# A change to a kernel

A Trainium2 kernel in Tile for eight cores. Each change is traced through the code before it is run; then its result is given, and at the end why.

## The inputs

From the reference program:

~~~python
D_MODEL = 1024
BATCH = 1
SEQ = 128
DEPTH = 2
DEC_BATCH = 1
DEC_SEQ = 256
PAST_LEN = 128
GRID_W = 64
MIX_WIDTH = D_MODEL
GM_HEADS = 4
GM_HEAD_DIM = 64
GM_WIDTH = GM_HEADS * GM_HEAD_DIM
CHUNK = 128
HY_WIDTH = MIX_WIDTH // 4
HY_ORDER = 2
HY_SHORT = 3
HY_EMB_DIM = 33
HY_FILTER_HIDDEN = 64
HY_DECAY_TARGET = 1e-2
HY_DECAY_PCT_SHORT = 0.3
HY_DECAY_PCT_LONG = 1.5
MLA_NOPE = 64
MLA_ROPE = 32
MLA_V = 64
MLA_WIDTH = MIX_WIDTH - GM_WIDTH - HY_WIDTH
MLA_HEADS = MLA_WIDTH // MLA_V
MLA_Q_LORA = D_MODEL // 4
MLA_KV_LORA = D_MODEL // 8
ROPE_THETA = 10000.0
Q_BLOCK = 128
SPLIT_SIZES = (GM_WIDTH, GM_WIDTH, 3 * HY_WIDTH, MLA_Q_LORA, MLA_KV_LORA, MLA_ROPE)
SPLIT_POINTS = tuple(int(s) for s in np.cumsum(SPLIT_SIZES)[:-1])
IN_COLS = sum(SPLIT_SIZES)
MOE_GROUPS = 4
MOE_EXPERTS_PER_GROUP = 8
MOE_N_EXPERTS = MOE_GROUPS * MOE_EXPERTS_PER_GROUP
MOE_TOP_K = 2
MOE_D_EXPERT = 256
ALPHA = (2.0 * DEPTH) ** 0.25
BETA = (8.0 * DEPTH) ** -0.25
LN_EPS = 1e-5
~~~

## The kernel

This version passes the check below. Parts that the changes do not touch are left out, as marked.

~~~python
import math
import ml_dtypes
import numpy as np
import concourse.bass as bass
from concourse import mybir
F32 = mybir.dt.float32
BF = mybir.dt.bfloat16
ALU = mybir.AluOpType
ACT = mybir.ActivationFunctionType
AX = mybir.AxisListType
G8 = [list(range(8))]
ALL = ("core_a", "core_b", "hbm")
HALF = ("core_a", "core_b")
ALPHA = 4.0 ** 0.25
SCALE = 1.0 / math.sqrt(96.0)
MAGIC = 12582912.0
def input_shard_spec():
    return {
        "x_prompt": (None, ALL, None),
        "x_sample": (None, ALL, None),
        "gm_ln_g": (None, ALL),
        "gm_ln_b": (None, ALL),
        "gm_ws": (None, HALF, None, None),
        "gm_bs": (None, HALF, None),
        "hy_bias": (None, None, ALL),
        "mla_wuq": (None, None, ALL),
# ... lines 27 to 31 left out
def _tables():
    def cs(L):
        n = np.arange(L)
        om = (np.arange(L) + 0.5) * np.pi / L
        a = np.outer(n, om)
        return np.cos(a), np.sin(a)
    def tiles(m):
        k = m.shape[0] // 128
        return m.reshape(k, 128, m.shape[1]).transpose(1, 0, 2).reshape(128, -1)
# ... lines 41 to 45 left out
    def feats(L):
        t = np.linspace(0.0, 1.0, L)[:, None]
        w = 2.0 * math.pi * np.arange(L)[:, None] / L
        f = np.linspace(1e-4, 15, 16)[None]
        return np.concatenate([t, np.cos(f * w), -np.sin(f * w)], -1)
# ... lines 51 to 60 left out
    row = np.repeat(np.arange(4), 64)
    col = np.tile(np.arange(64), 4)
# ... lines 63 to 72 left out
    cg = np.repeat(np.cos(ang), 2, axis=1)
    for j, m in enumerate((cg, sg)):
        cst[:, :, 960 + 64 * j : 1024 + 64 * j] = m.reshape(2, 128, 32).transpose(1, 0, 2).reshape(128, 64)
    return packed, cst.astype(np.float32)
def kernel(tc, ins, outs):
    nc = tc.nc
    t_pack, t_cst = [nc.inline_tensor(a, name=f"tab{i}") for i, a in enumerate(_tables())]
    import contextlib
    with contextlib.ExitStack() as es:
        cp = es.enter_context(tc.sbuf_pool(name="cp", bufs=1))
# ... lines 83 to 85 left out
        def C(shape, dt, name):
            return cp.tile(shape, dt, name=name, tag=name)
        def W(shape, dt, name, bufs=1):
            return wp.tile(shape, dt, name=name, tag=name, bufs=bufs)
        def PS(shape=(128, 512), dt=F32):
            return pp.tile(list(shape), dt, name="ps", tag="ps")
        def mm(out, lhsT, rhs, start, stop):
            return nc.tensor.matmul(out, lhsT, rhs, start=start, stop=stop)
        def xchg(out, in_, **kw):
            with tc.collective(replica_groups=G8, shared_outs=[out], sems=1) as cc:
                inc = cc.remote_dma_broadcast_einops(out, in_, remote_sem=cc.sems[0], **kw)
                cc.wait_inc(cc.sems[0], inc, acquire=[out])
        def xchgs(outs_, ins_, **kw):
            with tc.collective(replica_groups=G8, shared_outs=list(outs_), sems=len(outs_)) as cc:
                incs = [cc.remote_dma_broadcast_einops(o, i, remote_sem=q, **kw) for o, i, q in zip(outs_, ins_, cc.sems)]
                for o, inc, q in zip(outs_, incs, cc.sems):
                    cc.wait_inc(q, inc, acquire=[o])
        TRIPS = ((0, 2), (2, 4), (4, 8))
        class Gathered:
            def __init__(self, nm, h):
                t = W([128, 3072], BF, nm)
                self.v = [t[:, 384 * a : 384 * b].rearrange("p (r f) -> p r f", r=8) for a, b in TRIPS]
                xchgs(self.v, [h[:, a:b].rearrange("p d t -> p (d t)") for a, b in TRIPS], repeat="R p f -> S p R f")
            def tiles(self, k0, k1):
                for v, (a, b) in zip(self.v, TRIPS):
                    if a <= k0 and k1 <= b:
                        return v.rearrange("p r (d t) -> p d r t", t=48)[:, k0 - a : k1 - a]
        def after(inst, *deps):
            for d in deps:
                if d is not None:
                    tc.add_manual_dep(
                        inst.ins,
                        d.ins.name,
                        mybir.DependencyInfo(mybir.DependencyClass.Sync, mybir.DependencyReason.DATA),
                        reason="pace",
                    )
        V, S, P, T = nc.vector, nc.scalar, nc.gpsimd, nc.tensor
        ld = nc.sync.dma_start
        ld2 = nc.scalar.dma_start
        ld3 = nc.gpsimd.dma_start
        SET_EXP, SET_GELU, SET_SILU = "natural_log_exp_and_others", "gelu_apprx_tanh_and_others", "silu_and_others"
        table = nc.scalar.preload_act_table_set
        crow = C([16, 128], BF, "crow")
        ld(out=crow[0:8, :], in_=ins["c_ctx"].rearrange("(k p) -> k p", p=128))
        ld3(out=crow[8:16, :], in_=ins["c"].rearrange("o (k p) -> (o k) p", p=128))
        pk = C([128, 2688], BF, "pk")
        ld2(out=pk[:, 0:128], in_=t_pack[:, 0:128])
        xrow = C([48, 1024], BF, "xrow")
        ld2(out=xrow[0:16, :], in_=ins["x_prompt"][0])
        ld2(out=xrow[16:48, :], in_=ins["x_sample"][0])
        pid = nc.sync.partition_id()
        table(SET_SILU)
        wm_n = [0]
        def load_wm(l, c0, dep=None):
            t = W([128, 8, 256], BF, "wm", bufs=2)
            i = ld(out=t[:], in_=ins["w_mod"][l, :, c0].rearrange("(k p) c -> p k c", p=128))
            after(i, dep)
            return t
        wmA = load_wm(0, bass.ds(pid * 256, 256))
        vecs = C([88, 128], BF, "vecs")
        cs = C([16, 128], F32, "cs")
        S.activation(cs[:], crow[:], ACT.Silu)
        table(SET_EXP)
        bmr = C([98, 128], BF, "bmr")
        ld(out=bmr[0:96, :], in_=ins["b_mod"].rearrange("l (k p) -> (l k) p", p=128))
        for i, nm in enumerate(["ln_in_g", "ln_in_b"]):
            ld(out=vecs[8 * i : 8 * i + 8, :], in_=ins[nm].rearrange("(k p) -> k p", p=128))
        for i, nm in enumerate(["ln1_g", "ln1_b", "ln2_g"]):
            ld3(out=vecs[16 + 16 * i : 32 + 16 * i, :], in_=ins[nm].rearrange("l (k p) -> (l k) p", p=128))
        ld3(out=vecs[84:85, :].rearrange("o (l i) -> o l i", l=2), in_=ins["hy_f_b1"].rearrange("(o l) i -> o l i", o=1))
        ld3(out=vecs[85:86, :].rearrange("o (l i) -> o l i", l=2), in_=ins["hy_f_b2"].rearrange("(o l) i -> o l i", o=1))
        ld3(out=vecs[86:88, :].rearrange("j (l i) -> j l i", l=2), in_=ins["hy_f_freq"].rearrange("l j i -> j l i"))
        cst = C([128, 1088], F32, "cst")
        zt, eyef, rope = cst[0:33, 0:384], cst[:, 384:512], cst[:, 512:768]
        rtc = cst[:, 960:1024].rearrange("p (t c) -> p t c", t=2)
        rts = cst[:, 1024:1088].rearrange("p (t i two) -> p t i two", t=2, two=2)
        dec = cst[:, 768:960].rearrange("p (t d c) -> p t d c", t=3, d=2)
        wi = {}
        def load_win(l, parts_, dep=None):
            if l not in wi:
                wi[l] = W([128, 8, 608], BF, "wi")
            t = wi[l]
            v = ins["w_in"][l].rearrange("(k p) n -> p k n", p=128)
            for n in parts_:
                if n < 2:
                    i = ld(out=t[:, 4 * n : 4 * n + 4, 0:416], in_=v[:, 4 * n : 4 * n + 4, 1280:1696])
                else:
                    c0 = (256 + pid * 32, 256 + (pid + 1 - 2 * (pid % 2)) * 32, pid * 32, 512 + pid * 32, 768 + pid * 32, 1024 + pid * 32)[n - 2]
                    i = ld(out=t[:, :, 352 + 32 * n : 384 + 32 * n], in_=v[:, :, bass.ds(c0, 32)])
                after(i, dep)
        load_win(0, (0,))
        w1 = C([33, 2, 64], BF, "w1")
        ld(out=w1[:], in_=ins["hy_f_w1"].rearrange("l i o -> i l o"))
        ld(out=cst[0:33, 0:384], in_=t_cst[0, 0:33, 0:384])
        ld3(out=vecs[64:80, :], in_=ins["ln2_b"].rearrange("l (k p) -> (l k) p", p=128))
        ld3(out=vecs[80:84, :], in_=ins["mla_gq"].rearrange("l (k p) -> (l k) p", p=128))
        idb = pk[:, 0:128]
        cSv = pk[:, 128:640].rearrange("p (k f) -> p k f", k=2)
        sSv = pk[:, 640:1152].rearrange("p (k f) -> p k f", k=2)
        icS = pk[:, 1152:1664].rearrange("p (k f) -> p k f", k=2)
        isS = pk[:, 1664:2176].rearrange("p (k f) -> p k f", k=2)
        cPv, sPv, icP, isP = [pk[:, 2176 + 128 * j : 2304 + 128 * j] for j in range(4)]
        onesD = C([128, 128], BF, "onesD")
        V.memset(onesD[:], 1.0 / 1024.0)
# ... lines 190 to 199 left out
        def rsq(a):
            S.activation(a, a, ACT.Ln)
            S.activation(a, a, ACT.Exp, scale=-0.5)
        def ln_half(t, tb, j):
            h = slice(4 * j, 4 * j + 4)
            S.activation(tb[:, h, 48:96], t[:, h], ACT.Square)
            V.tensor_copy(tb[:, h, 0:48], t[:, h])
        def ln_new():
            return W([128, 8, 96], BF, "tb")
        MIX = {mybir.EngineType.PE, mybir.EngineType.DVE, mybir.EngineType.Activation}
# ... lines 210 to 215 left out
        for d in range(8):
            T.transpose(psx[:, d * 64 : d * 64 + 48], xrow[:, d * 128 : d * 128 + 128], idb[0:48, 0:48])
        psc = PS((128, 1024), BF)
        for j in range(2):
            T.transpose(psc[:, 16 * j : 16 * j + 16], chl[:, j], idb[0:16, 0:16])
        sc4 = C([128, 8, 4], BF, "sc4")
        V.tensor_copy(sc4[:], psc[:, 0:32].rearrange("p (c k) -> p k c", c=4))
# ... lines 223 to 226 left out
        ln_half(x0, tb, 1)
        got = []
        def modmm(wts, out, n):
            ps = PS()
            pv = ps[:, 0 : n * 4].rearrange("p (i c) -> p i c", c=4)
            for i in range(n):
                w = wts[i // 2]
                for k in range(8):
                    mm(pv[:, i, :], w[:, k, (i % 2) * 128 : (i % 2) * 128 + 128], sc4[:, k, :], k == 0, k == 7)
            hi = W([128, n, 2], F32, f"modhi{n}")
            got.append(V.tensor_copy(hi[:], pv[:, :, 0:2]))
            return V.tensor_tensor(out, pv[:, :, 2:4], hi[:], ALU.add)
        mod = {l: C([128, 6, 8, 2], F32, f"mod{l}") for l in range(2)}
        mA = C([128, 2, 2], F32, "mA")
        modmm([wmA], mA[:], 2)
        load_win(0, (1, 2, 3, 4), got[0])
        w2 = C([128, 64], BF, "w2")
        ld(out=w2[:], in_=ins["hy_f_w2"].rearrange("l i o -> (l i) o"))
        vcv = C([8, 96], BF, "vcv")
        after(ld(out=vcv[0:6, :].rearrange("r (q c) -> r q c", q=3), in_=ins["hy_conv_w"].rearrange("l j (q c) -> (l j) q c", c=256)[:, :, bass.ds(pid * 32, 32)]), got[0])
        after(ld(out=vcv[6:8, :].rearrange("r (q c) -> r q c", q=3), in_=ins["hy_conv_b"].rearrange("l (q c) -> l q c", c=256)[:, :, bass.ds(pid * 32, 32)]), got[0])
        ld2(out=bmr[96:98, :], in_=ins["gm_bs"].rearrange("l o q -> (l o) q"))
        gA = C([128, 8, 4], F32, "gA")
        xchg(gA[:], mA[:].rearrange("p a b -> p (a b)"), repeat="R p f -> S p R f")
        def bc8(ap):
            return ap.unsqueeze(1).to_broadcast([128, 8, 48])
        def ln_part(t, tb, hs):
            S.activation(tb[:, hs, 48:96], t, ACT.Square)
            V.tensor_copy(tb[:, hs, 0:48], t)
        def ln_stats(t, tb):
            ps = PS()
            for d in range(8):
                mm(ps[:, 0:96], onesD[:], tb[:, d, :], d == 0, d == 7)
            var = W([128, 48], F32, "var")
# ... lines 261 to 265 left out
            for j in range(2):
                hs = slice(4 * j, 4 * j + 4)
                V.tensor_tensor(dm[:, hs], t[:, hs], ps[:, 0:48].unsqueeze(1).to_broadcast([128, 4, 48]), ALU.subtract)
            return dm, var
        vT = C([128, 96], F32, "vT")
        bmT = C([128, 98], F32, "bmT")
        psv = PS((128, 1024), BF)
        T.transpose(psv[:, 128:224], bmr[0:96, :], idb[0:96, 0:96])
        T.transpose(psv[:, 0:64], vecs[0:64, :], idb[0:64, 0:64])
        V.tensor_copy(bmT[:, 0:96], psv[:, 128:224])
        V.tensor_copy(vT[:, 0:64], psv[:, 0:64])
        bsc = bmT[:, 0:96].rearrange("p (g x) -> p g x", x=24)[:, :, 8:16]
        V.tensor_scalar(bsc, bsc, 1.0, None, ALU.add)
        dv = ln_stats(x0, tb)
        vTa = C([128, 80], F32, "vTa")
        def vec(nm, l, t=vT):
            base = {"in_g": 0, "in_b": 8, "ln1_g": 16, "ln1_b": 32, "ln2_g": 48, "ln2_b": 64}[nm] + 8 * l
            return t[:, base : base + 8]
        def addbias(l, v0, nv, src):
            V.tensor_tensor(
                mod[l][:, v0 : v0 + nv].rearrange("p v d c -> p (v d) c"),
                src,
                bmT[:, 48 * l + 8 * v0 : 48 * l + 8 * (v0 + nv)].unsqueeze(2).to_broadcast([128, 8 * nv, 2]),
                ALU.add,
            )
        def expand(dst, src2, eng):
            i = eng.tensor_copy(dst[:, :, 0:16], src2[:, :, 0:1].to_broadcast([128, 8, 16]))
            eng.tensor_copy(dst[:, :, 16:48], src2[:, :, 1:2].to_broadcast([128, 8, 32]))
            return i
        def lnmod(l, vsh, vsc, gcol, bcol, eng=None, dep=None):
            e = eng or P
            a3 = W([128, 8, 2], F32, "a3", bufs=2)
            b2 = W([128, 8, 2], F32, "b2", bufs=2)
            gb = gcol.unsqueeze(2).to_broadcast([128, 8, 2])
            bb = bcol.unsqueeze(2).to_broadcast([128, 8, 2])
            after(e.tensor_tensor(a3[:], mod[l][:, vsc], gb, ALU.mult), dep)
            A = W([128, 8, 48], F32, "Aexp", bufs=2)
            expand(A, a3, e)
            after(P.tensor_tensor(b2[:], mod[l][:, vsc], bb, ALU.mult), dep)
            P.tensor_tensor(b2[:], b2[:], mod[l][:, vsh], ALU.add)
            B = W([128, 8, 48], F32, "Bexp", bufs=2)
            expand(B, b2, P)
            return A[:], B[:]
        def gates(l, dep=None):
            g1 = W([128, 8, 48], F32, "g1")
            after(expand(g1, mod[l][:, 2], P), dep)
            return g1
        def ln_apply(dv, AB, hb, hf=None):
            dm, var = dv
            A, B = AB
            dA = W([128, 8, 48], F32, "afft")
            for j in range(2):
                hs = slice(4 * j, 4 * j + 4)
                V.tensor_tensor(dA[:, hs], dm[:, hs], A[:, hs], ALU.mult)
                V.tensor_tensor(dA[:, hs], dA[:, hs], var[:].unsqueeze(1).to_broadcast([128, 4, 48]), ALU.mult)
                i = V.tensor_tensor(hb[:, hs], dA[:, hs], B[:, hs], ALU.add)
            if hf is not None:
                V.tensor_tensor(hf[:], dA[:], B, ALU.add)
            return dm, var, i
        def ln_end(t, tb, AB, hb, hf=None):
            return ln_apply(ln_stats(t, tb), AB, hb, hf)
        def warm(rhs, n):
            ps = PS()
            for i in range(n):
                mm(ps[:, 0:384], idb, rhs, True, True)
        def resid(parts, nm, l):
            dm, var, _ = parts
            r = W([128, 8, 48], F32, "resid", bufs=2)
            after(P.tensor_tensor(r[:], dm[:], bc8(var[:]), ALU.mult), parts[2])
            P.tensor_tensor(r[:], r[:], vec(nm + "_g", l, vTa).unsqueeze(2).to_broadcast([128, 8, 48]), ALU.mult)
            P.tensor_tensor(r[:], r[:], vec(nm + "_b", l, vTa).unsqueeze(2).to_broadcast([128, 8, 48]), ALU.add)
            return r
        w1f = C([33, 128], F32, "w1f")
        P.tensor_copy(w1f[:], w1[:].rearrange("p l o -> p (l o)"))
        ps1 = PS()
        mm(ps1[:, 0:384], w1f[:], zt, True, True)
        psw = PS((128, 1024), BF)
        T.transpose(psw[:, 64:88], vecs[64:88, :], idb[64:88, 64:88])
        fq = C([128, 2], F32, "fq")
        fb = C([128, 2], F32, "fb")
        magic = C([128, 1], F32, "magic")
        P.memset(magic[:], MAGIC)
        S.copy(vT[:, 64:88], psw[:, 64:88])
        S.activation(fq[:], vT[:, 86:88], ACT.Copy, scale=1.0 / (2.0 * math.pi))
        for j in range(2):
            S.activation(fb[:, j : j + 1], vT[:, 84 + j : 85 + j], ACT.Copy, scale=fq[:, j : j + 1])
        def sin_a(ps, j):
            a = W([128, 384], F32, "ugz")
            S.activation(a[:], ps, ACT.Identity, scale=fq[:, j : j + 1], bias=fb[:, j : j + 1])
            k = W([128, 384], F32, "uge")
            S.activation(k[:], a[:], ACT.Identity, bias=magic[:])
            return a, k
        def sin_b(ak, j):
            a, k = ak
            V.scalar_tensor_tensor(k[:], k[:], MAGIC, a[:], ALU.subtract, ALU.subtract)
            o = C([128, 384], F32, f"fh{j}")
            S.activation(o[:], k[:], ACT.Sin, scale=-2.0 * math.pi * (1.0 - 2e-7))
            return o
# ... lines 364 to 367 left out
        b2 = C([128, 8, 2], F32, "b2_in")
        V.tensor_tensor(a3[:], mod[0][:, 1], vec("in_g", 0).unsqueeze(2).to_broadcast([128, 8, 2]), ALU.mult)
        V.tensor_tensor(b2[:], mod[0][:, 1], vec("in_b", 0).unsqueeze(2).to_broadcast([128, 8, 2]), ALU.mult)
        V.tensor_tensor(b2[:], b2[:], mod[0][:, 0], ALU.add)
        xn = W([128, 8, 48], F32, "afft")
        for j in range(2):
            hs = slice(4 * j, 4 * j + 4)
            V.tensor_tensor(xn[:, hs], dv[0][:, hs], dv[1][:].unsqueeze(1).to_broadcast([128, 4, 48]), ALU.mult)
        h = W([128, 8, 48], BF, "hsend")
        streams = ((0, 16), (16, 48))
        def by_stream(j, o, i_, m, op):
            hs = slice(4 * j, 4 * j + 4)
            for c, (t0, t1) in enumerate(streams):
                last = V.tensor_tensor(o[:, hs, t0:t1], i_[:, hs, t0:t1], m[:, hs, c : c + 1].to_broadcast([128, 4, t1 - t0]), op)
            return last
        xm = W([128, 8, 48], F32, "Aexp", bufs=2)
# ... lines 384 to 388 left out
        hT = Gathered("hT", h)
        fh1 = sin_b(ak, 0)
        V.tensor_scalar(vTa[:], vT[:, 0:80], ALPHA, None, ALU.mult)
        w2f = C([128, 128], F32, "w2f")
        P.memset(w2f[:], 0.0)
        for l in range(2):
            after(P.tensor_copy(w2f[64 * l : 64 * l + 64, 64 * l : 64 * l + 64], w2[64 * l : 64 * l + 64, :]), sent)
        warm(h[:].rearrange("p d t -> p (d t)"), 2)
        ps2 = PS()
        mm(ps2[:, 0:384], w2f[:], fh1[:], True, True)
        ak = sin_a(ps2[:, 0:384], 1)
        xres = resid(parts, "in", 0)
        fhs = []
        def filter_net():
            fhs.append(sin_b(ak, 1))
            table(SET_EXP)
            load_psb = PS((128, 1024), BF)
            T.transpose(load_psb[:, 0:2], bmr[96:98, :], idb[96:98, 96:98])
            S.copy(bmT[:, 96:98], load_psb[:, 0:2])
            T.transpose(load_psb[0:96, 8:16], vcv[:], idb[0:8, 0:8])
            S.copy(vT[0:96, 88:96], load_psb[0:96, 8:16])
        load_win(0, (5, 6, 7), sent)
        after(ld(out=cst[:, 384:1088], in_=t_cst[bass.ds(pid, 1), :, 384:1088].rearrange("o p f -> (o p) f")), sent)
        w3 = C([128, 4, 32], BF, "w3")
        after(ld(out=w3[:], in_=ins["hy_f_w3"].rearrange("l i (q c) -> (l i) q c", c=256)[:, :, bass.ds(pid * 32, 32)]), sent)
        w3f = C([128, 128], F32, "w3f")
        P.tensor_copy(w3f[:], w3[:].rearrange("p q c -> p (q c)"))
        def gld(out, in_):
            after(ld(out=out, in_=in_), sent)
        gkv = C([128, 2, 128], BF, "gkv")
        gld(gkv[:], ins["mla_gkv"].rearrange("l c -> (l c)").partition_broadcast(128))
        hyb = C([128, 2, 2, 32], BF, "hyb")
        gld(hyb[:], ins["hy_bias"].rearrange("l o c -> (l o c)").partition_broadcast(128))
        gld(pk[:, 128:2688], t_pack[:, 128:2688])
        cckv = C([128, 2, 128], BF, "cckv")
        gld(cckv[:], ins["cache_ckv"][0].rearrange("l p c -> p l c"))
# ... lines 425 to 436 left out
        wr = C([128, 16, 36], BF, "wr")
        after(ld3(out=wr[:, :, 0:4], in_=ins["moe_w_gr"].rearrange("l (k p) g -> p (l k) g", p=128)), sent)
        after(ld3(out=wr[:, :, 4:36], in_=ins["moe_w_er"].rearrange("l (k p) g e -> p (l k) (g e)", p=128)), sent)
        brr = C([1, 2, 36], BF, "brr")
        after(ld3(out=brr[:, :, 0:4], in_=ins["moe_b_gr"].rearrange("(o l) g -> o l g", o=1)), sent)
        after(ld3(out=brr[:, :, 4:36], in_=ins["moe_b_er"].rearrange("(o l) g e -> o l (g e)", o=1)), sent)
        KA, KB = {}, {}
        FP = {}
        def filters_a(l):
            ps = PS()
            pv = ps[:, 0:384].rearrange("p (t q) -> p t q", t=3)
            lr = slice(64 * l, 64 * l + 64)
            for t in range(3):
                mm(pv[:, t, :], fhs[0][lr, t * 128 : t * 128 + 128], w3f[lr, :], True, True)
            F = W([128, 3, 2, 2, 32], F32, "F")
            pv4 = ps[:, 0:384].rearrange("p (t o d c) -> p t o d c", t=3, o=2, d=2)
            for o in range(2):
                V.tensor_tensor(F[:, :, o], pv4[:, :, o], dec, ALU.mult)
            PM = W([128, 3, 2, 2, 32], BF, "PM")
            P.tensor_tensor(PM[:, :, 0], F[:, :, :, 0], F[:, :, :, 1], ALU.add)
            P.tensor_tensor(PM[:, :, 1], F[:, :, :, 0], F[:, :, :, 1], ALU.subtract)
            FP[l] = PM
        def filters_b(l):
            PM = FP[l]
            ps = PS()
            kv = ps[:, 0:384].rearrange("p (r f q) -> p r f q", r=2, f=3)
            for r, (fp, fs) in enumerate(((cPv, cSv), (sPv, sSv))):
                mm(kv[:, r, 0, :], fp, PM[:, 0, r].rearrange("p o c -> p (o c)"), True, True)
                for ft in range(2):
                    for nt in range(2):
                        mm(kv[:, r, 1 + ft, :], fs[:, nt, ft * 128 : ft * 128 + 128], PM[:, 1 + nt, r].rearrange("p o c -> p (o c)"), nt == 0, nt == 1)
            kv5 = ps[:, 0:384].rearrange("p (r f o c) -> p r f o c", r=2, f=3, o=2)
            for o in range(2):
                ka = C([128, 2, 3, 32], F32, f"KA{l}{o}")
                kb = C([128, 2, 3, 32], F32, f"KB{l}{o}")
                V.tensor_tensor(ka[:, 0], kv5[:, 0, :, o, :], hyb[:, l, o, :].unsqueeze(1).to_broadcast([128, 3, 32]), ALU.add)
                P.tensor_scalar(ka[:, 0, 0], ka[:, 0, 0], 1.0 / 128, None, ALU.mult)
                P.tensor_scalar(ka[:, 0, 1:3], ka[:, 0, 1:3], 1.0 / 256, None, ALU.mult)
                P.tensor_copy(ka[:, 1], ka[:, 0])
                V.tensor_scalar(kb[:, 1, 0], kv5[:, 1, 0, o, :], 1.0 / 128, None, ALU.mult)
                V.tensor_scalar(kb[:, 1, 1:3], kv5[:, 1, 1:3, o, :], 1.0 / 256, None, ALU.mult)
                P.tensor_scalar(kb[:, 0], kb[:, 1], -1.0, None, ALU.mult)
                KA[l, o], KB[l, o] = ka, kb
# ... lines 480 to 486 left out
        brf = C([1, 2, 36], F32, "brf")
        def swap_neg(dst, src):
            d = dst.rearrange("p k (i two) -> p k i two", two=2)
            s = src.rearrange("p k (i two) -> p k i two", two=2)
            P.tensor_scalar(d[:, :, :, 0], s[:, :, :, 1], -1.0, None, ALU.mult)
            P.tensor_copy(d[:, :, :, 1], s[:, :, :, 0])
        def prep(l):
            ps = PS((128, 1024), BF)
            T.transpose(ps[:, 0:128], wsr[:, l, :], idb)
            T.transpose(ps[:, 128:256], cckv[:, l, :], idb)
            T.transpose(ps[0:32, 256:384], ckpe[:, l, :], idb)
            V.tensor_copy(wsT[:, l, :], ps[:, 0:128])
            V.tensor_copy(ckT[:, l, 128:256], ps[:, 128:256])
            V.tensor_copy(kT[64:96, l, 128:256], ps[0:32, 256:384])
        def prep_p(l):
            P.tensor_copy(wqx[:, l, :, 0:64], wuq[:, l, :, 0:64])
            swap_neg(wqx[:, l, :, 64:96], wuq[:, l, :, 64:96])
            P.tensor_copy(wqx[:, l, :, 96:128], wuq[:, l, :, 64:96])
# ... lines 505 to 510 left out
        wg, wu, wd = {}, {}, {}
        def load_wout(l, dep):
            t = W([128, 8, 1024], BF, "wo")
            v = ins["w_out"][l]
            after(ld(out=t[0:32], in_=v[0:256].rearrange("(r c) n -> c r n", c=32)), dep)
            after(ld(out=t[32:64], in_=v[256:512].rearrange("(r c) n -> c r n", c=32)), dep)
            after(ld(out=t[64:128], in_=v[512:1024].rearrange("(r c) n -> c r n", c=64)), dep)
            wo[l] = t
        def load_gu(l, es_, dep, parts_="gu"):
            for e in es_:
                for which, nm, got in (("g", "moe_w_gate", wg), ("u", "moe_w_up", wu)):
                    if (l, e) not in got and which in parts_:
                        got[l, e] = W([128, 8, 256], BF, f"w{which}{e}")
                        after(ld(out=got[l, e][:], in_=ins[nm][l, e].rearrange("(k p) f -> p k f", p=128)), dep)
        def load_down(l, dep):
            for e in range(4):
                a = W([128, 2, 1024], BF, f"wd{e}")
                after(ld(out=a[:], in_=ins["moe_w_down"][l, e].rearrange("(k p) d -> p k d", p=128)), dep)
                wd[l, e] = a
        def mixers(l, hT, on_arrival, hook=None):
            mixT = W([128, 8, 48], BF, "mixT")
            mixers_(l, hT, on_arrival, mixT, hook)
            mixA = W([128, 8, 48], BF, "mixA")
            xchg(mixA[:], mixT[:], rearrange="R p S t -> S p R t")
            return mixA
        def mixers_(l, hT, on_arrival, mixT, hook):
# ... lines 537 to 541 left out
            SO = 130
            def inorder(eng, k0, k1, s):
                a, b_, t0, t1 = (0, 128, 0, 16) if s == 0 else (SO, SO + 256, 16, 48)
                o = hTc[:, k0:k1, a:b_].rearrange("p d (r t) -> p d r t", r=8)
                i_ = hT.tiles(k0, k1)[:, :, :, t0:t1]
                return S.copy(o, i_) if eng is S else eng.tensor_copy(o, i_)
            first = inorder(V, 0, 2, 0)
            inorder(V, 0, 2, 1)
# ... lines 550 to 556 left out
            def projT(lhs, M):
                ps = PS()
                for k in range(8):
                    mm(ps[0:M, 0:386], lhs(k), hTc[:, k, :], k == 0, k == 7)
                return ps
            tm = [PS() for t in range(3)]
            def tok(t, h):
                o = SO + (t - 1) * 128 if t else 0
                for k in range(4 * h, 4 * h + 4):
                    mm(tm[t][:, 0:256], hTc[:, k, o : o + 128], wil[:, k, 256:512], k == 0, k == 7)
            for t in range(3):
                tok(t, 0)
            def mixw(r0, r1, stream):
                return mixT[r0:r1, :, 0:16] if stream == 0 else mixT[r0:r1, :, 16:48]
            def strm(ap, s):
                return (ap[:, 0:128] if s == 0 else ap[:, 128:384]).rearrange("p (r t) -> p r t", r=8)
            def strg(ap, s):
                return (ap[:, 0:128] if s == 0 else ap[:, SO : SO + 256]).rearrange("p (r t) -> p r t", r=8)
            ms = W([128, 6], F32, "ms")
            junk = W([128, 128], F32, "junk")
            gx = W([128, 3, 128], F32, "gx")
            for t in range(3):
                tok(t, 1)
                S.activation(junk[:], tm[t][:, 0:128], ACT.Square, scale=1.0 / math.sqrt(128.0), accum_out=ms[:, t : t + 1])
                S.copy(gx[:, t], tm[t][:, 128:256])
            V.tensor_scalar(ms[:, 0:3], ms[:, 0:3], 1e-6, None, ALU.add)
            rsq(ms[:, 0:3])
            ckn = W([128, 3, 128], BF, "ckn")
            def norm(t):
                V.scalar_tensor_tensor(ckn[:, t], tm[t][:, 0:128], ms[:, t : t + 1], gkv[:, l, :], ALU.mult, ALU.mult)
            kpb = W([128, 3, 32], BF, "kpb")
# ... lines 588 to 601 left out
            V.tensor_scalar(gz[:], gz[:], -80.0, None, ALU.max)
            S.copy(kpb[:, 0], gx[:, 0, 0:32])
            V.tensor_tensor(ka_[:], kx, rtc, ALU.mult)
            V.tensor_tensor(kb_[:, :, :, 0], kxp[:, :, :, 1], rts[:, :, :, 0], ALU.mult)
# ... lines 606 to 609 left out
            def cq(j):
                psq = projT(lambda k: wil[:, k, 128 * j : 128 * j + 128], 128)
                S.activation(cqT[:, j], psq[:, 0:386], ACT.Copy, scale=vT[:, 80 + 2 * l + j : 81 + 2 * l + j])
                S.activation(sqT[:, j], psq[:, 0:386], ACT.Square)
            cq(0)
            psh = projT(lambda k: wil[:, k, 512:608], 96)
            zc = W([96, 386], F32, "zc")
            S.activation(zc[:], psh[0:96, 0:386], ACT.Identity, bias=vT[0:96, 94 + l : 95 + l], scale=vT[0:96, 89 + 3 * l : 90 + 3 * l])
            pst = PS((128, 1024), BF)
            for t in range(3):
                T.transpose(pst[:, t * 128 : t * 128 + 128], ckn[:, t, :], idb)
            for t in range(3):
                T.transpose(pst[0:32, 384 + t * 128 : 512 + t * 128], kpb[:, t, :], idb)
            S.copy(ckT[:, l, 256:512], pst[:, 128:384])
            S.copy(ckT[:, l, 0:128], pst[:, 0:128])
            S.activation(ge[:], gz[:], ACT.Exp, scale=-1.0)
            S.activation(ge[:], ge[:], ACT.Ln, bias=one1[:])
            S.activation(ge[:], ge[:], ACT.Exp, scale=-1.0)
            V.scalar_tensor_tensor(zc[:, 1:386], psh[0:96, 0:385], vT[0:96, 88 + 3 * l : 89 + 3 * l], zc[:, 1:386], ALU.mult, ALU.add)
            V.scalar_tensor_tensor(zc[:, 0:385], psh[0:96, 1:386], vT[0:96, 90 + 3 * l : 91 + 3 * l], zc[:, 0:385], ALU.mult, ALU.add)
            V.tensor_copy(kT[64:96, l, 256:512], pst[0:32, 512:768])
            V.tensor_copy(kT[64:96, l, 0:128], pst[0:32, 384:512])
            V.tensor_tensor(ge[:], ge[:], vu, ALU.mult)
            cq(1)
            if l == 0:
                filters_a(0)
                prep(0)
            psz = PS()
            pz = psz[:, 0:288].rearrange("p (t c) -> p t c", t=3)
            for t in range(3):
                o = SO + (t - 1) * 128 if t else 0
                T.transpose(pz[:, t, :], zc[:, o : o + 128], eyef[0:96, 0:96])
            uu = W([128, 3, 32], BF, "uu", bufs=2)
            V.tensor_copy(uu[:], pz[:, :, 64:96])
            bst = W([128, 3, 6], F32, "bst")
            bag = W([128, 3, 2], F32, "bag")
            for t in range(3):
                V.bn_stats(bst[:, t], ge[:, t, 0:64])
            psk = PS()
# ... lines 649 to 655 left out
                for j in range(2):
                    mm(psr[:, t : t + 1], sqT[:, j, o : o + 128], ones[:, 0:1], j == 0, j == 1)
            qT = W([96, 386], BF, "qT")
            qr = W([128, 256], F32, "qr")
            V.tensor_tensor(qr[64:128], psq[64:128, SO : SO + 256], rope[64:128], ALU.mult)
            S.copy(kT[0:64, l, :], psk[0:64, :])
            S.copy(qT[0:64, :], psq[0:64, 0:386])
            S.copy(qT[64:96, 0:128], psq[96:128, 0:128])
            for t in range(3):
                V.bn_aggr(bag[:, t], bst[:, t])
            V.tensor_scalar(ms[:, 3:6], bag[:, :, 1], 1e-5, None, ALU.add)
            V.tensor_tensor(qT[64:96, SO : SO + 256], qr[64:96], qr[96:128], ALU.add)
            if l == 0:
                filters_b(0)
            psv_ = PS()
            for t in range(4):
                mm(psv_[:, t * 64 : t * 64 + 64], ckT[:, l, t * 128 : t * 128 + 128], wukv[:, l, 64:128], True, True)
            rq = W([128, 3], F32, "rq")
            S.activation(rq[:], psr[:, 0:3], ACT.Ln, bias=eps6[:], scale=1.0 / 256)
            S.activation(rq[:], rq[:], ACT.Exp, bias=lsc[:], scale=-0.5)
            rsq(ms[:, 3:6])
            vn = W([128, 3, 32], F32, "vn")
            P.tensor_tensor(vn[:], ge[:, :, 0:32], bag[:, :, 0:1].to_broadcast([128, 3, 32]), ALU.subtract)
            P.tensor_tensor(vn[:], vn[:], ms[:, 3:6].unsqueeze(2).to_broadcast([128, 3, 32]), ALU.mult)
            P.tensor_tensor(vn[:], vn[:], gmg[:, l].unsqueeze(1).to_broadcast([128, 3, 32]), ALU.mult)
            vh = W([128, 3, 32], BF, "vh")
            P.tensor_tensor(vh[:], vn[:], gmb[:, l].unsqueeze(1).to_broadcast([128, 3, 32]), ALU.add)
            x1 = W([128, 3, 32], F32, "x1")
            S.copy(x1[:], pz[:, :, 0:32])
            S.copy(vv[:, :, 0:64], psv_[:, 0:256].rearrange("p (t c) -> p t c", t=4))
            if l == 0:
                hook()
            def spec_mm(u):
                ps = PS()
                U = ps[:, 0:288].rearrange("p (s f c) -> p s f c", s=3, f=3)
                for s in range(3):
                    fp, fs = (sPv, sSv) if s == 1 else (cPv, cSv)
                    mm(U[:, s, 0, :], fp, u[:, 0, :], True, True)
                    for ft in range(2):
                        for nt in range(2):
                            mm(U[:, s, 1 + ft, :], fs[:, nt, ft * 128 : ft * 128 + 128], u[:, 1 + nt, :], nt == 0, nt == 1)
                return U
            def spec_mul(U, o):
                a = W([128, 2, 3, 32], F32, "Ya")
                b_ = W([128, 2, 3, 32], F32, "Yb")
                y = W([128, 2, 3, 32], BF, "Y")
                V.tensor_tensor(a[:], U[:, 0:2], KA[l, o][:], ALU.mult)
                V.tensor_tensor(b_[:], U[:, 1:3], KB[l, o][:], ALU.mult)
                V.tensor_tensor(y[:], a[:], b_[:], ALU.add)
                return y
# ... lines 706 to 709 left out
            def score(t):
                k0, kn = (0, 128) if t == 0 else (128, 384)
                o = SO + (t - 1) * 128 if t else 0
                sps[t] = PS()
                mm(sps[t][:, 0:kn], qT[:, o : o + 128], kT[:, l, k0 : k0 + kn], True, True)
            def soft_a(t):
                V.tensor_reduce(mx[:, t : t + 1], sps[t][:, 0 : 128 if t == 0 else 384], AX.X, ALU.max)
            def soft_b(t):
                kn = 128 if t == 0 else 384
                ps = sps[t]
                V.tensor_scalar(nb[:, t : t + 1], mx[:, t : t + 1], rq[:, t : t + 1], -1.0, ALU.mult, ALU.mult)
                S.activation(pbf[:, t, 0:kn], ps[:, 0:kn], ACT.Exp, bias=nb[:, t : t + 1], scale=rq[:, t : t + 1])
            psp = {}
            pT = W([128, 3, 384], BF, "pT")
            def turn(t):
                n = 1 if t == 0 else 3
                psp[t] = PS((128, 1024), BF)
                for kt in range(n):
                    T.transpose(psp[t][:, kt * 128 : kt * 128 + 128], pbf[:, t, kt * 128 : kt * 128 + 128], idb)
            def keep(t, eng):
                n = 1 if t == 0 else 3
                (S.copy if eng is S else V.tensor_copy)(pT[:, t, 0 : n * 128], psp[t][:, 0 : n * 128])
            U = spec_mm(uu)
            score(1)
            score(2)
            score(0)
            a = W([128, 2, 3, 32], F32, "Ya")
            b_ = W([128, 2, 3, 32], F32, "Yb")
            Y = W([128, 2, 3, 32], BF, "Y")
            V.tensor_tensor(a[:], U[:, 0:2], KA[l, 0][:], ALU.mult)
            V.tensor_tensor(b_[:], U[:, 1:3], KB[l, 0][:], ALU.mult)
            soft_a(1)
            i = V.tensor_tensor(Y[:], a[:], b_[:], ALU.add)
            if l == 0:
                late0(i)
            soft_b(1)
            ps = PS()
            pc = ps[:, 0:96].rearrange("p (t c) -> p t c", t=3)
            mm(pc[:, 0, :], icP, Y[:, 0, 0, :], True, False)
            mm(pc[:, 0, :], isP, Y[:, 1, 0, :], False, True)
            for nt in range(2):
                for i in range(4):
                    ft, m = i // 2, i % 2
                    g = (icS, isS)[m]
                    mm(pc[:, 1 + nt, :], g[:, ft, nt * 128 : nt * 128 + 128], Y[:, m, 1 + ft, :], i == 0, i == 3)
            uu = W([128, 3, 32], BF, "uu", bufs=2)
            soft_a(2)
# ... lines 757 to 762 left out
            U = spec_mm(uu)
# ... lines 764 to 772 left out
            def values(t):
                n = 1 if t == 0 else 3
                for kt in range(n):
                    mm(psm[:, t * 128 : t * 128 + 128], vv[:, kt + (t > 0), :], pT[:, t, kt * 128 : kt * 128 + 128], kt == 0, kt == n - 1)
# ... lines 777 to 779 left out
            Y = spec_mul(U, 1)
            V.scalar_tensor_tensor(gm_[:], pg, bmT[:, 96 + l : 97 + l], ge[:, :, 64:96], ALU.add, ALU.mult)
            rden = W([64, 384], F32, "rden")
            S.activation(rden[:], psm[64:128, 0:384], ACT.Ln)
# ... lines 784 to 791 left out
            for t in range(3):
                T.transpose(psg[0:32, t * 128 : t * 128 + 128], gm_[:, t, :], idb)
            warm(hTc[:, 0, 0:384], 9)
            S.copy(mixw(0, 32, 0), strm(psg[0:32], 0))
            S.copy(mixw(0, 32, 1), strm(psg[0:32], 1))
            for s in range(2):
                V.tensor_tensor(mixw(32, 64, s), strm(psi[0:32], s), strg(zc[32:64], s), ALU.mult)
# ... lines 799 to 808 left out
        def later(i):
            if i == 0:
                modmm(wmC, mC[:], 6)
                xchg(gC[:], mC[:].rearrange("p a b -> p (a b)"), repeat="R p f -> S p R f")
                filters_a(1)
                prep(1)
                prep_p(1)
            elif i == 1:
                filters_b(1)
                addbias(1, 0, 6, gC[:].rearrange("p r (i c) -> p (r i) c", c=2))
            else:
                late["ABx"] = lnmod(1, 0, 1, vec("ln2_g", 0), vec("ln2_b", 0))
                late["AB1"] = lnmod(1, 3, 4, vec("ln1_g", 1), vec("ln1_b", 1))
                late["g1"] = gates(1)
        def layer(l, mixA, xres, AB, g12, on_mix, on_h2):
            g1 = g12
            es4 = contextlib.ExitStack()
            es4.enter_context(tc.manual_schedule(engines=MIX))
            t1 = W([128, 8, 48], F32, "tin")
            tb = ln_new()
            first = None
            for d0, d1 in ((0, 5), (5, 8)):
# ... lines 831 to 833 left out
                for dd in range(d0, d1):
                    for r in range(8):
                        i = mm(py[:, dd - d0, :], wo[l][:, r, dd * 128 : dd * 128 + 128], mixA[:, r, :], r == 0, r == 7)
                        first = first or i
                V.tensor_tensor(t1[:, hs], py, g1[:, hs], ALU.mult)
                V.tensor_tensor(t1[:, hs], t1[:, hs], xres[:, hs], ALU.add)
                ln_part(t1[:, hs], tb, hs)
            on_mix(first)
            hf = W([128, 8, 48], F32, "hf")
            h2 = W([128, 8, 48], BF, "hsend")
            dv = ln_stats(t1, tb)
            warm(tb[:, 0:4].rearrange("p d t -> p (d t)"), 17)
            parts = ln_apply(dv, AB, h2, hf)
# ... lines 847 to 853 left out
            L = W([48, 36], F32, "L")
# ... lines 855 to 863 left out
            em = W([48, 4, 8], F32, "em")
            V.tensor_tensor(em[:], L[:, 4:36].rearrange("p (g e) -> p g e", g=4), gm[:].unsqueeze(2).to_broadcast([48, 4, 8]), ALU.mult)
            ein = W([48, 8], F32, "ein")
            V.tensor_reduce(ein[:], em[:].rearrange("p g e -> p e g"), AX.X, ALU.add)
# ... lines 868 to 880 left out
            dw = W([48, 4, 8], BF, "dw")
            V.tensor_tensor(dw[:], gm[:].unsqueeze(2).to_broadcast([48, 4, 8]), es_[:].unsqueeze(1).to_broadcast([48, 4, 8]), ALU.mult)
            dwA = W([48, 8, 4], BF, "dwA")
            xchg(dwA[:], dw[:].rearrange("p g e -> p (g e)").rearrange("p (s j) -> p s j", s=8), rearrange="R p S t -> S p R t")
# ... lines 885 to 888 left out
            def weights():
                for e in range(4):
                    ps = PS()
                    for r in range(8):
                        mm(ps[:, r * 48 : r * 48 + 48], dwA[:, r, e : e + 1].to_broadcast([48, 128]), idb[0:48, 0:48], True, True)
                    V.tensor_copy(wb[:, e], ps[:, 0:384])
            hid = W([128, 4, 2, 384], BF, "hid")
            def hid_one(e, f, gu):
                sw = W([128, 384], BF, "sw", bufs=2)
                P.tensor_tensor(sw[:], gu[0][:], wb[:, e], ALU.mult)
                V.tensor_tensor(hid[:, e, f], gu[1][:, 0:384], sw[:], ALU.mult)
# ... lines 900 to 937 left out
            for d0, d1 in pieces:
                pc, rc = part[:, 384 * d0 : 384 * d1], rec[:, 384 * d0 : 384 * d1]
                pv4 = pc.rearrange("p (s d t) -> p s d t", s=8, t=48)
                for dd in range(d0, d1):
# ... lines 942 to 945 left out
                    pv = ps[:, 0:384].rearrange("p (r t) -> p r t", r=8)
                    for c, ts in enumerate((slice(0, 16), slice(16, 48))):
                        o, g = pv4[:, :, dd - d0, ts], mod[l][:, 5, dd, c : c + 1]
                        if dd % 2:
                            V.tensor_scalar(o, pv[:, :, ts], g, None, ALU.mult)
# ... lines 951 to 953 left out
            for d0, d1 in pieces:
# ... lines 955 to 957 left out
                for x in (xhi, xlo):
                    mm(ps[:, 0:n], idb, x[:, hs].rearrange("p d t -> p (d t)"), x is xhi, False)
                for r in range(8):
                    mm(ps[:, 0:n], idb, rc[:, r, :], False, r == 7)
                pv = ps[:, 0:n].rearrange("p (d t) -> p d t", t=48)
                S.activation(tb[:, hs, 48:96], pv, ACT.Square)
                S.copy(tb[:, hs, 0:48], pv)
                S.copy(t2[:, hs], pv)
            return t2, tb, es5
        wmC = []
        wmB = []
        def arrive0(i):
            for j in range(2):
                wmB.append(load_wm(0, bass.ds(pid * 512 + 2048 + 256 * j, 256), i))
            load_wout(0, i)
            load_gu(0, (0,), i, "g")
        def late0(i):
            for j in range(2):
                wmC.append(load_wm(1, bass.ds(pid * 768 + 256 * j, 256), i))
            t = W([128, 8, 256], BF, "hT")
            after(ld(out=t[:], in_=ins["w_mod"][1, :, bass.ds(pid * 768 + 512, 256)].rearrange("(k p) c -> p k c", p=128)), i)
            wmC.append(t)
        mB = C([128, 4, 2], F32, "mB")
        def hook0():
            modmm(wmB, mB[:], 4)
            xchg(gB[:], mB[:].rearrange("p a b -> p (a b)"), repeat="R p f -> S p R f")
        mixA = mixers(0, hT, arrive0, hook0)
# ... lines 985 to 990 left out
        def mix0(i):
            load_gu(0, (0, 1), i)
        def h20(i):
            load_win(1, range(8), i)
            load_wout(1, i)
            load_gu(1, range(4), i)
# ... lines 997 to 1001 left out
        hT = Gathered("hT", h)
# ... lines 1003 to 1005 left out
        mixA = mixers(1, hT, lambda i: load_down(1, i))
# ... lines 1007 to 1011 left out
        PAIRS = ((0, 2), (2, 4), (4, 6), (6, 8))
# ... lines 1013 to 1027 left out
~~~

## The check

Each version is built for the chip and then run in the instruction-level simulator with its race detector on. The run must end, and the outputs must be finite and agree with the reference within bounds. A version can fail by a data race, a semaphore race, a deadlock, NaN or inf, wrong values, a read of memory that it has not written, or a refusal by the build. The simulator fills memory that was never written with NaN and refuses most reads of bytes that still belong to an earlier tile. Tile gives a tile its slot at its first write; tiles of one tag take their slots in the order in which the code first writes them, while other ready work may be reordered; a deadlock over slots is found when the kernel is built.

## Change 1, to the kernel above

~~~diff
--- before.py
+++ after.py
@@ -3,6 +3,7 @@
 import numpy as np
 import concourse.bass as bass
 from concourse import mybir
+from concourse.masks import make_identity
 F32 = mybir.dt.float32
 BF = mybir.dt.bfloat16
 ALU = mybir.AluOpType
@@ -127,11 +128,11 @@
         table = nc.scalar.preload_act_table_set
         crow = C([16, 128], BF, "crow")
         ld(out=crow[0:8, :], in_=ins["c_ctx"].rearrange("(k p) -> k p", p=128))
-        ld3(out=crow[8:16, :], in_=ins["c"].rearrange("o (k p) -> (o k) p", p=128))
         pk = C([128, 2688], BF, "pk")
-        ld2(out=pk[:, 0:128], in_=t_pack[:, 0:128])
+        make_identity(nc, pk[:, 0:128])
         xrow = C([48, 1024], BF, "xrow")
         ld2(out=xrow[0:16, :], in_=ins["x_prompt"][0])
+        ld2(out=crow[8:16, :], in_=ins["c"].rearrange("o (k p) -> (o k) p", p=128))
         ld2(out=xrow[16:48, :], in_=ins["x_sample"][0])
         pid = nc.sync.partition_id()
         table(SET_SILU)
@@ -288,10 +289,9 @@
                 bmT[:, 48 * l + 8 * v0 : 48 * l + 8 * (v0 + nv)].unsqueeze(2).to_broadcast([128, 8 * nv, 2]),
                 ALU.add,
             )
-        def expand(dst, src2, eng):
-            i = eng.tensor_copy(dst[:, :, 0:16], src2[:, :, 0:1].to_broadcast([128, 8, 16]))
-            eng.tensor_copy(dst[:, :, 16:48], src2[:, :, 1:2].to_broadcast([128, 8, 32]))
-            return i
+        def expand(dst, src2, eng, dep=None):
+            for c, (t0, t1) in enumerate(((0, 16), (16, 48))):
+                after(eng.tensor_copy(dst[:, :, t0:t1], src2[:, :, c : c + 1].to_broadcast([128, 8, t1 - t0])), dep)
         def lnmod(l, vsh, vsc, gcol, bcol, eng=None, dep=None):
             e = eng or P
             a3 = W([128, 8, 2], F32, "a3", bufs=2)
@@ -308,7 +308,7 @@
             return A[:], B[:]
         def gates(l, dep=None):
             g1 = W([128, 8, 48], F32, "g1")
-            after(expand(g1, mod[l][:, 2], P), dep)
+            expand(g1, mod[l][:, 2], P, dep)
             return g1
         def ln_apply(dv, AB, hb, hf=None):
             dm, var = dv
@@ -402,11 +402,6 @@
         def filter_net():
             fhs.append(sin_b(ak, 1))
             table(SET_EXP)
-            load_psb = PS((128, 1024), BF)
-            T.transpose(load_psb[:, 0:2], bmr[96:98, :], idb[96:98, 96:98])
-            S.copy(bmT[:, 96:98], load_psb[:, 0:2])
-            T.transpose(load_psb[0:96, 8:16], vcv[:], idb[0:8, 0:8])
-            S.copy(vT[0:96, 88:96], load_psb[0:96, 8:16])
         load_win(0, (5, 6, 7), sent)
         after(ld(out=cst[:, 384:1088], in_=t_cst[bass.ds(pid, 1), :, 384:1088].rearrange("o p f -> (o p) f")), sent)
         w3 = C([128, 4, 32], BF, "w3")
@@ -572,6 +567,13 @@
                 return (ap[:, 0:128] if s == 0 else ap[:, 128:384]).rearrange("p (r t) -> p r t", r=8)
             def strg(ap, s):
                 return (ap[:, 0:128] if s == 0 else ap[:, SO : SO + 256]).rearrange("p (r t) -> p r t", r=8)
+            if l == 0:
+                pse = PS((128, 1024), BF)
+                T.transpose(pse[:, 0:2], bmr[96:98, :], idb[96:98, 96:98])
+                T.transpose(pse[0:96, 8:16], vcv[:], idb[0:8, 0:8])
+                V.tensor_copy(bmT[:, 96:98], pse[:, 0:2])
+                V.tensor_copy(vT[0:96, 88:96], pse[0:96, 8:16])
+                filters_a(0)
             ms = W([128, 6], F32, "ms")
             junk = W([128, 128], F32, "junk")
             gx = W([128, 3, 128], F32, "gx")
@@ -629,11 +631,11 @@
             V.scalar_tensor_tensor(zc[:, 0:385], psh[0:96, 1:386], vT[0:96, 90 + 3 * l : 91 + 3 * l], zc[:, 0:385], ALU.mult, ALU.add)
             V.tensor_copy(kT[64:96, l, 256:512], pst[0:32, 512:768])
             V.tensor_copy(kT[64:96, l, 0:128], pst[0:32, 384:512])
+            if l == 0:
+                prep(0)
+                filters_b(0)
             V.tensor_tensor(ge[:], ge[:], vu, ALU.mult)
             cq(1)
-            if l == 0:
-                filters_a(0)
-                prep(0)
             psz = PS()
             pz = psz[:, 0:288].rearrange("p (t c) -> p t c", t=3)
             for t in range(3):
@@ -665,8 +667,6 @@
                 V.bn_aggr(bag[:, t], bst[:, t])
             V.tensor_scalar(ms[:, 3:6], bag[:, :, 1], 1e-5, None, ALU.add)
             V.tensor_tensor(qT[64:96, SO : SO + 256], qr[64:96], qr[96:128], ALU.add)
-            if l == 0:
-                filters_b(0)
             psv_ = PS()
             for t in range(4):
                 mm(psv_[:, t * 64 : t * 64 + 64], ckT[:, l, t * 128 : t * 128 + 128], wukv[:, l, 64:128], True, True)
@@ -683,8 +683,6 @@
             x1 = W([128, 3, 32], F32, "x1")
             S.copy(x1[:], pz[:, :, 0:32])
             S.copy(vv[:, :, 0:64], psv_[:, 0:256].rearrange("p (t c) -> p t c", t=4))
-            if l == 0:
-                hook()
             def spec_mm(u):
                 ps = PS()
                 U = ps[:, 0:288].rearrange("p (s f c) -> p s f c", s=3, f=3)
@@ -741,6 +739,7 @@
             soft_a(1)
             i = V.tensor_tensor(Y[:], a[:], b_[:], ALU.add)
             if l == 0:
+                hook()
                 late0(i)
             soft_b(1)
             ps = PS()
~~~

### Trace

**Step 1. The hunks, in order.**
- Import: adds `make_identity`.
- Prologue: `pk[:, 0:128]` is filled by `make_identity` instead of a DMA from `t_pack`. `crow[8:16]` moves from the gpsimd queue to the scalar queue.
- `expand`: takes `dep`, applies it to both copies, and now returns nothing.
- `gates`: passes `dep` into `expand`.
- `filter_net`: loses one PS tile, two transposes and two scalar copies that wrote `bmT[:, 96:98]` and `vT[0:96, 88:96]`.
- `mixers_`, after `strg`: for `l == 0`, a PS tile `pse`, the two transposes, two Vector copies, and `filters_a(0)`.
- `mixers_`, after the `kT` copies: `prep(0)` and `filters_b(0)`; both old places are removed.
- `hook()` moves from before `spec_mm` to just before `late0(i)`; tags `ps`, `wm`, `modhi4`, buffers `mB`, `gB`.

**Step 2. Who writes `pk[:, 0:128]` before its first reader?** The first printed reader is `T.transpose(psx[...], xrow[...], idb[0:48, 0:48])`, far below. `idb = pk[:, 0:128]` is the same slice. The helper receives a 128 by 128 bf16 AP in SBUF. Its body is not printed; by name it writes ones on the diagonal and zeros elsewhere, over the square it is given. The later `gld(pk[:, 128:2688], t_pack[:, 128:2688])` starts at column 128, so the two writers are disjoint. Tile tracks the write by access history, so the transposes wait for it. No uncovered byte appears.

**Step 3. `crow`.** Rows 0 to 7 come from `ld`, rows 8 to 15 from `ld2`, together all 16 rows that `S.activation(cs[:], crow[:], ACT.Silu)` reads. Does leaving gpsimd lose a cast? The Trainium skill's DMA page ties casts to the software path. The replaced load targeted a bf16 tile, and some of the printed inputs, such as `c_ctx` on `ld` and `x_sample` on `ld2`, already go to bf16 tiles on hardware queues. The dtype of `c` is not printed, but nothing marks it as different. The activation waits for both DMAs through Tile, not through queue order.

**Step 4. `expand` returning None.** The printed callers are `expand(A, a3, e)`, `expand(B, b2, P)` and `expand(g1, mod[l][:, 2], P, dep)`; none uses a result. First trip: c=0, columns 0:16, source column 0:1. Last trip: c=1, columns 16:48, source 1:2, width 32. These match the old lines. With `dep=None`, `after` skips at `if d is not None`. Closed there.

**Step 5. The moved bias and conv transposes.** Who reads `vT[0:96, 88:96]` and `bmT[:, 96:98]` first? `zc` reads `vT[0:96, 94 + l ...]` after `psh`, and `gm_` reads `bmT[:, 96 + l]` near the end. Both follow the new block in code. The sources are `bmr[96:98]` from `ld2` and `vcv[0:8]` from two loads covering rows 0:6 and 6:8. `pse` gets columns 0:2 on 128 partitions and 8:16 on 96 partitions; both counts are even and word aligned, the form the Trainium skill's PSUM page calls exact. The Vector copies read exactly those ranges. Vector reading PSUM and writing fp32 SBUF is legal. Layer 1 skips the block but uses the same persistent `C` tiles, whose columns already hold both layers' values.

**Step 6. Does `filters_a(0)` have its inputs at the earlier point?** It reads `fhs[0]`, `w3f` and `dec`. `fhs` is appended only in `filter_net`, whose call is in left-out lines. The printed code below the new place that could have supplied it, `arrive0` and `hook0`, does not call it. `filter_net` also carries `table(SET_EXP)`, which fits a call ahead of `rsq(ms[:, 0:3])`, itself shortly after the new block. The call site stays unseen, a small residue. `w3f` is written by `P.tensor_copy` from `w3`, and `dec` comes from the `cst` load; both are issued in the code above `mixers`, paced only by `sent`. Neither waits on anything in the mixer, so there is no cycle.

**Step 7. PSUM slots around the new block.** The pool's `bufs` is not printed; PSUM has 8 banks, and each PS tile is one. At the block `tm[0..2]` are open, with half their sums (k 0 to 3). Then come `pse` and the `filters_a` tile: five. Does either need a `tm` tile released? `pse` ends with its two Vector copies and the filter tile with the `dec` multiplies, all placed before `tok(t, 1)`. So a later tile can wait for these without needing the second half of `tm`. The open accumulation in `tm` is untouched, since live tiles never share a bank. The later code already holds three score tiles with more beside them.

**Step 8. `prep(0)` and `filters_b(0)` at the new place.** `filters_b` reads `FP[0]`, set by `filters_a(0)` earlier in code; `hyb` and `pk` are loaded above the mixer. The order a, then b still holds. The `F` and `PM` tags have one slot; layer 1's `filters_a(1)` comes in `later(0)`, after `filters_b(0)` has read `PM`. At this point the psh and pst reads precede on Vector, so prep's and `filters_b`'s tiles find banks. `prep(0)` writes `ckT[:, l, 128:256]` and `kT[64:96, l, 128:256]`, disjoint from the neighbouring 0:128 and 256:512 writes, and before the `psk`, `psv_` and score readers. `KA` and `KB` are complete before the first `spec` multiply in code order.

**Step 9. Does late `hook()` create a slot cycle on `wm`?** The tag has two slots: wmA takes one, the two wmB tiles follow, wmC's two come after. `late0(i)` is now directly behind `hook()`, so wmC's first writes wait for the hook's matmuls reading wmB. Those matmuls wait for DMAs issued in `arrive0` and for `sc4`. Nothing in the hook waits for `late0`. On PE the hook stands after `score(0)`; its `ps` is the fifth beside U and three scores. U has been read by the two multiplies into `a` and `b_`. The Vector ops of `modmm` come after Y and before the `nb` of `soft_b(1)`; they need only the PE result. No cycle.

**Step 10. The exchange of `gB`.** `hook` still calls one `xchg` per core, the same order on all eight, before the `mixA` exchange. Its semaphore is its own collective's `sems=1`, so the move adds no shared increments. Does anything read `gB` between the old and new place? The printed lines there (`spec_mm`, scores, Y) do not; the first consumer is left out. `i` passed to `late0` is still the Y instruction, as `hook` has its own scope.

**Step 11. Weighing.** No printed line fails. The riskiest new access is `filters_a(0)` reading `fhs[0]` so early; `fhs.append(sin_b(ak, 1))` sits with `table(SET_EXP)`, which the nearby `rsq` needs, and so points to an earlier call. Next is the `wm` reuse, closed by `hook()` standing before `late0(i)`. The forecast is that the version passes, with leftover doubt on the unseen call sites.

Verdict before the run: it passes the check (chance of passing: 83 in 100).

### Result

The version failed with a data race.

~~~text
concourse.bass_interp.WorkerRaceCondition: Worker process crashed during simulation: 1 (exit code 1), 2 (exit code 1), 3 (exit code 1), 4 (exit code 1), 5 (exit code 1), 6 (exit code 1), 7 (exit code 1), 8 (exit code 1)
Worker 1 raised bass_rust.PsumBankConflict: PSUM bank conflict (core 0): PE WRITE(ps_405) and the earlier PE WRITE(ps_405) both use PSUM bank 5, partitions 0-31, and nothing orders them: the earlier instruction is PE instruction #106 and engine PE is only synchronized with PE instructions through #75. PSUM collision: two Tensor Engine matmuls from different row tiles (stationary operands at SBUF partitions 96 and 0, tiling mode 32x128) write the same PSUM bank quadrant (partitions 0-127 and 0-95) without ordering. The PE array runs different row tiles of one tiling mode concurrently; on trn2 t [cut]
Prior Instruction I-406 :  PE Matmult out=[dt.bfloat16@ps_405_set:[[1024, 128], [1, 2]]] in=[dt.bfloat16@pk_107_set+258144:[[2688, 2], [1, 2]], dt.bfloat16@bmr_125_set+12288:[[128, 2], [1, 128]]] start_tensor_calc=True stop_tensor_calc=True is_transpose=True tile_size=(32, 128) tile_position=(96, 0) ldweights=False  layer=timed_kernel
Current Instruction I-407 :  PE Matmult out=[dt.bfloat16@ps_405_set+8:[[1024, 96], [1, 8]]] in=[dt.bfloat16@pk_107_set:[[2688, 8], [1, 8]], dt.bfloat16@vcv_210_set:[[96, 8], [1, 96]]] start_tensor_calc=True stop_tensor_calc=True is_transpose=True tile_size=(32, 128) tile_position=(0, 0) ldweights=False  update:S[PE_88]+=14 layer=timed_kernel
Prior Instruction Traceback:
File "kernel.py", line 983, in kernel
mixA = mixers(0, hT, arrive0, hook0)
File "kernel.py", line 527, in mixers
mixers_(l, hT, on_arrival, mixT, hook)
File "kernel.py", line 572, in mixers_
T.transpose(pse[:, 0:2], bmr[96:98, :], idb[96:98, 96:98])
~~~

## Trying a fix

The message, cut after "on trn2 t", names two TensorE writes to `ps_405`, bank 5. Prior I-406 transposes `bmr[96:98]` from row tile 96 onto partitions 0-127; current I-407 transposes `vcv` from row tile 0 onto 0-95. PE #106 is I-406, and PE is synchronized only through #75. Tile gives these two TensorE instructions queue order alone, which does not separate different row tiles of one tiling mode in one bank quadrant. In `filter_net` an `S.copy` read the bank between these transposes; the change placed both before the Vector copies. The repair tried here puts a completed wait between them. Moving the `bmT` copy up does so: it waits for I-406, and I-407 waits for that bank read. A second PS tile would also do, but takes another bank. The transposes of `prep` all start at row 0.

~~~diff
--- before.py
+++ after.py
@@ -571,6 +571,6 @@
                 pse = PS((128, 1024), BF)
                 T.transpose(pse[:, 0:2], bmr[96:98, :], idb[96:98, 96:98])
+                V.tensor_copy(bmT[:, 96:98], pse[:, 0:2])
                 T.transpose(pse[0:96, 8:16], vcv[:], idb[0:8, 0:8])
-                V.tensor_copy(bmT[:, 96:98], pse[:, 0:2])
                 V.tensor_copy(vT[0:96, 88:96], pse[0:96, 8:16])
                 filters_a(0)
~~~

The chain transpose, Vector copy, transpose restores the form that passed in `filter_net`, with Vector in place of Scalar. The tile count stays the same. PE now waits for one Vector copy, which needs only earlier PE work, so no cycle appears. The failing version was built, so `fhs[0]` existed when `filters_a(0)` was traced. What remains is a later race or wrong value, hidden behind the first fault, in the moved filters or hook; that risk is modest. Chance of passing: 88 in 100.

The patched version passed the check.

The run confirms the cure in the simulator; the patched version was not run on a chip. The change stays whole. It gives up an overlap: `T.transpose(pse[0:96, 8:16], ...)` and the TensorE work queued behind it wait for one Vector copy. "which needs only earlier PE work" is false: in Vector's queue that copy also stands behind such copies as `first = inorder(V, 0, 2, 0)`, which need the gathered `hT`.

## Why change 1 failed

The deciding rule is in the Trainium skill's PSUM page: TensorE writes from different row tiles of one tiling mode into one bank and quadrant can collide unless software orders them, and disjoint columns do not help. What protected these lines before was `S.copy(bmT[:, 96:98], load_psb[:, 0:2])`, a read of the bank by another engine, which Tile does order against both writes. The hazard is real on a chip: the page measured error 1004 or silently wrong sums for such matmul pairs; this transpose pair itself was not run there.

The trace in hindsight. Step 5 went wrong. It checked sources, columns, alignment and readers of both transposes, but not the start partitions of their stationary operands. By closing there it took two writes by one engine to disjoint columns of one tile as safe, without giving a reason.

Step 7's "live tiles never share a bank" speaks of different tiles and says nothing about two writes inside `pse`.

Step 1 recorded that two scalar copies went with the removed block, but no step asked what waits went with them. The old order was transpose, copy, transpose, copy; the new one puts both copies last. That difference is printed in the diff, and together with the row-tile rule it shows the fault before any run.

The doubt of step 11, `filters_a(0)` so early, is not the fault: the patched version keeps that call in the same place. The same step's "No printed line fails" is false.

To carry over. When two TensorE transposes or matmuls write one PSUM bank and quadrant with no completed wait between them, for instance because a change moved the copy that stood between them, compare the start partitions of their stationary operands: if they fall in different row tiles of one tiling mode, queue order is not enough to keep the writes apart.
